# Splitting some expert-row gathers of the last token tile into two indirect DMAs, with the indices of the upper partitions copied down by the sync queue

A Trainium2 kernel in raw Bass, reviewed for correctness before it was run.

## The reference

~~~python
import math
import jax, jax.numpy as jnp
from jax import lax
import numpy as np
D_MODEL = 1024
BATCH = 1
SEQ = 512
DEPTH = 1
SB_HEADS = 8
SB_HEAD_DIM = 64
SB_WIDTH = SB_HEADS * SB_HEAD_DIM
SB_BLOCK = 128
GDN_HEADS = 4
GDN_HEAD_DIM = 128
GDN_WIDTH = GDN_HEADS * GDN_HEAD_DIM
GDN_CONV = 4
GDN_CHUNK = 64
D_MIX = SB_WIDTH + GDN_WIDTH
D_IN = 3 * SB_WIDTH + 4 * GDN_WIDTH + 2 * GDN_HEADS
PEER_HEADS = 8
PEER_NKEYS = 128
PEER_EXPERTS = PEER_NKEYS * PEER_NKEYS
PEER_DKEY = 256
PEER_HALF = PEER_DKEY // 2
PEER_TOPK = 16
PEER_TOKEN_BLOCK = 128
EPS = 1e-6
kernel_name = 'hybrid_stickbreak_gdn_peer'
def rms_norm(x, g):
    xf = x.astype(jnp.float32)
    y = xf * lax.rsqrt(jnp.mean(xf * xf, axis=-1, keepdims=True) + EPS)
    return (y * g.astype(jnp.float32)).astype(x.dtype)
def l2_normalize(x):
    return x * lax.rsqrt(jnp.sum(x * x, axis=-1, keepdims=True) + EPS)
def stick_breaking_attention(q, k, v):
    dtype = v.dtype
    q, k, v = (t.astype(jnp.float32) for t in (q, k, v))
    seq, head_dim = q.shape[2], q.shape[3]
    scale = head_dim ** -0.5
    outs = []
    for blk in range(seq // SB_BLOCK):
        start, end = blk * SB_BLOCK, (blk + 1) * SB_BLOCK
        z = jnp.einsum('bhqd,bhkd->bhqk', q[:, :, start:end], k[:, :, :end]) * scale
        causal = jnp.arange(end)[None, :] < (start + jnp.arange(SB_BLOCK))[:, None]
        log_keep = jnp.where(causal, jax.nn.log_sigmoid(-z), 0.0)
        rest = lax.cumsum(log_keep, axis=3, reverse=True) - log_keep
        weights = jnp.where(causal, jnp.exp(jax.nn.log_sigmoid(z) + rest), 0.0)
        outs.append(jnp.einsum('bhqk,bhkd->bhqd', weights, v[:, :, :end]))
    return jnp.concatenate(outs, axis=2).astype(dtype)
def causal_depthwise_conv(x, w):
    width, seq = w.shape[0], x.shape[1]
    xp = jnp.pad(x, ((0, 0), (width - 1, 0), (0, 0)))
    return sum(w[i] * xp[:, i:i + seq] for i in range(width))
def gated_delta_rule_chunked(q, k, v, g, beta):
    bsz, heads, seq, dk = q.shape
    dv = v.shape[-1]
    c = GDN_CHUNK
    n = seq // c
    q, k, v = (t.reshape(bsz, heads, n, c, -1) for t in (q, k, v))
    g = g.reshape(bsz, heads, n, c)
    beta = beta.reshape(bsz, heads, n, c)
    gc = lax.cumsum(g, axis=3)
    lower_incl = jnp.tril(jnp.ones((c, c), dtype=bool))
    lower_strict = jnp.tril(jnp.ones((c, c), dtype=bool), -1)
    diff = gc[..., :, None] - gc[..., None, :]
    decay_in = jnp.exp(jnp.where(lower_incl, diff, -jnp.inf))
    k_beta = k * beta[..., None]
    a_mat = jnp.where(lower_strict, jnp.einsum('bhnid,bhnjd->bhnij', k_beta, k) * decay_in, 0.0)
    eye = jnp.eye(c, dtype=q.dtype)
    t_inv = lax.linalg.triangular_solve(a_mat + eye, jnp.broadcast_to(eye, a_mat.shape),
                                        left_side=True, lower=True, unit_diagonal=True)
    u = jnp.einsum('bhnij,bhnjd->bhnid', t_inv, v * beta[..., None])
    w = jnp.einsum('bhnij,bhnjd->bhnid', t_inv, k_beta * jnp.exp(gc)[..., None])
    attn_intra = jnp.where(lower_incl, jnp.einsum('bhnid,bhnjd->bhnij', q, k) * decay_in, 0.0)
    q_dec = q * jnp.exp(gc)[..., None]
    k_dec = k * jnp.exp(gc[..., -1:] - gc)[..., None]
    chunk_decay = jnp.exp(gc[..., -1])
    def step(state, inp):
        q_c, k_c, u_c, w_c, a_c, d_c = inp
        v_new = u_c - jnp.einsum('bhcd,bhde->bhce', w_c, state)
        o_c = jnp.einsum('bhcd,bhde->bhce', q_c, state) + jnp.einsum('bhij,bhje->bhie', a_c, v_new)
        state = state * d_c[..., None, None] + jnp.einsum('bhcd,bhce->bhde', k_c, v_new)
        return state, o_c
    xs = tuple(jnp.moveaxis(t, 2, 0) for t in (q_dec, k_dec, u, w, attn_intra, chunk_decay))
    state0 = jnp.zeros((bsz, heads, dk, dv), dtype=q.dtype)
    _, o = lax.scan(step, state0, xs)
    return jnp.moveaxis(o, 0, 2).reshape(bsz, heads, seq, dv)
def gated_deltanet(qkv, z, a, b, conv_w, a_log, dt_bias, out_g):
    bsz, seq, _ = qkv.shape
    dtype = qkv.dtype
    f32 = jnp.float32
    qkv = jax.nn.silu(causal_depthwise_conv(qkv.astype(f32), conv_w.astype(f32)))
    qkv = qkv.reshape(bsz, seq, 3, GDN_HEADS, GDN_HEAD_DIM).transpose(2, 0, 3, 1, 4)
    q = l2_normalize(qkv[0]) * GDN_HEAD_DIM ** -0.5
    k = l2_normalize(qkv[1])
    v = qkv[2]
    beta = jax.nn.sigmoid(b.astype(f32)).transpose(0, 2, 1)
    g = (-jnp.exp(a_log.astype(f32)) * jax.nn.softplus(a.astype(f32) + dt_bias.astype(f32))).transpose(0, 2, 1)
    o = gated_delta_rule_chunked(q, k, v, g, beta)
    o = rms_norm(o.transpose(0, 2, 1, 3), out_g) * jax.nn.silu(
        z.astype(f32).reshape(bsz, seq, GDN_HEADS, GDN_HEAD_DIM))
    return o.reshape(bsz, seq, GDN_WIDTH).astype(dtype)
def peer_ffn(h, w_q, keys1, keys2, u_tab, v_tab):
    bsz, seq, d = h.shape
    tokens = bsz * seq
    hf = h.reshape(tokens, d)
    q = (hf @ w_q).astype(jnp.float32).reshape(tokens, PEER_HEADS, 2, PEER_HALF)
    s1 = jnp.einsum('thd,hnd->thn', q[:, :, 0], keys1.astype(jnp.float32))
    s2 = jnp.einsum('thd,hnd->thn', q[:, :, 1], keys2.astype(jnp.float32))
    v1, i1 = lax.top_k(s1, PEER_TOPK)
    v2, i2 = lax.top_k(s2, PEER_TOPK)
    cand_score = (v1[..., :, None] + v2[..., None, :]).reshape(tokens, PEER_HEADS, PEER_TOPK * PEER_TOPK)
    cand_id = (i1[..., :, None] * PEER_NKEYS + i2[..., None, :]).reshape(tokens, PEER_HEADS, PEER_TOPK * PEER_TOPK)
    top_score, pos = lax.top_k(cand_score, PEER_TOPK)
    expert_id = jnp.take_along_axis(cand_id, pos, axis=-1)
    gate = jax.nn.softmax(top_score, axis=-1)
    n_blocks = tokens // PEER_TOKEN_BLOCK
    sel = PEER_HEADS * PEER_TOPK
    xs = (hf.reshape(n_blocks, PEER_TOKEN_BLOCK, d),
          expert_id.reshape(n_blocks, PEER_TOKEN_BLOCK, sel),
          gate.reshape(n_blocks, PEER_TOKEN_BLOCK, sel))
    def block(args):
        xb, idb, gb = args
        u_sel = u_tab[idb].astype(jnp.float32)
        act = jax.nn.gelu(jnp.einsum('tkd,td->tk', u_sel, xb.astype(jnp.float32)), approximate=False)
        return jnp.einsum('tk,tkd->td', gb * act, v_tab[idb].astype(jnp.float32))
    y = lax.map(block, xs)
    return y.reshape(bsz, seq, d).astype(h.dtype)
def hybrid_layer(x, norm1_g, w_in, sb_q_norm_g, sb_k_norm_g, sb_out_norm_g, gdn_conv_w, gdn_a_log,
                 gdn_dt_bias, gdn_out_norm_g, w_out, norm2_g, peer_w_q, peer_keys1, peer_keys2,
                 peer_u, peer_v):
    bsz, seq, _ = x.shape
    h = rms_norm(x, norm1_g)
    proj = h @ w_in
    o1 = 3 * SB_WIDTH
    o2 = o1 + 3 * GDN_WIDTH
    o3 = o2 + GDN_WIDTH
    sb = proj[..., :o1].reshape(bsz, seq, 3, SB_HEADS, SB_HEAD_DIM)
    gdn_qkv = proj[..., o1:o2]
    gdn_z = proj[..., o2:o3]
    gdn_a = proj[..., o3:o3 + GDN_HEADS]
    gdn_b = proj[..., o3 + GDN_HEADS:]
    q = rms_norm(sb[:, :, 0], sb_q_norm_g).transpose(0, 2, 1, 3)
    k = rms_norm(sb[:, :, 1], sb_k_norm_g).transpose(0, 2, 1, 3)
    v = sb[:, :, 2].transpose(0, 2, 1, 3)
    sb_o = stick_breaking_attention(q, k, v).transpose(0, 2, 1, 3)
    sb_o = rms_norm(sb_o, sb_out_norm_g).reshape(bsz, seq, SB_WIDTH)
    gdn_o = gated_deltanet(gdn_qkv, gdn_z, gdn_a, gdn_b, gdn_conv_w, gdn_a_log, gdn_dt_bias, gdn_out_norm_g)
    x = x + jnp.concatenate([sb_o, gdn_o], axis=-1) @ w_out
    x = x + peer_ffn(rms_norm(x, norm2_g), peer_w_q, peer_keys1, peer_keys2, peer_u, peer_v)
    return x
def setup_inputs(seed: int = 0) -> dict:
    key = jax.random.key(seed)
    ks = jax.random.split(key, 17)
    f32 = jnp.float32
    L = DEPTH
    def nrm(k, shape, scale):
        return jax.random.normal(k, shape, f32) * scale
    def gain(k, shape):
        return 1.0 + 0.02 * jax.random.normal(k, shape, f32)
    dt = jnp.exp(jax.random.uniform(ks[8], (L, GDN_HEADS), f32, math.log(1e-3), math.log(1e-1)))
    return {
        'x': jax.random.normal(ks[0], (BATCH, SEQ, D_MODEL), f32),
        'norm1_g': gain(ks[1], (L, D_MODEL)),
        'w_in': nrm(ks[2], (L, D_MODEL, D_IN), D_MODEL ** -0.5),
        'sb_q_norm_g': gain(ks[3], (L, SB_HEAD_DIM)),
        'sb_k_norm_g': gain(ks[4], (L, SB_HEAD_DIM)),
        'sb_out_norm_g': gain(ks[5], (L, SB_HEAD_DIM)),
        'gdn_conv_w': nrm(ks[6], (L, GDN_CONV, 3 * GDN_WIDTH), GDN_CONV ** -0.5),
        'gdn_a_log': jnp.log(jax.random.uniform(ks[7], (L, GDN_HEADS), f32, 1.0, 16.0)),
        'gdn_dt_bias': dt + jnp.log(-jnp.expm1(-dt)),
        'gdn_out_norm_g': gain(ks[9], (L, GDN_HEAD_DIM)),
        'w_out': nrm(ks[10], (L, D_MIX, D_MODEL), D_MIX ** -0.5),
        'norm2_g': gain(ks[11], (L, D_MODEL)),
        'peer_w_q': nrm(ks[12], (L, D_MODEL, PEER_HEADS * PEER_DKEY), D_MODEL ** -0.5),
        'peer_keys1': nrm(ks[13], (L, PEER_HEADS, PEER_NKEYS, PEER_HALF), PEER_HALF ** -0.5),
        'peer_keys2': nrm(ks[14], (L, PEER_HEADS, PEER_NKEYS, PEER_HALF), PEER_HALF ** -0.5),
        'peer_u': nrm(ks[15], (L, PEER_EXPERTS, D_MODEL), D_MODEL ** -0.5),
        'peer_v': nrm(ks[16], (L, PEER_EXPERTS, D_MODEL), PEER_TOPK ** -0.5),
    }
def reference(x, norm1_g, w_in, sb_q_norm_g, sb_k_norm_g, sb_out_norm_g, gdn_conv_w, gdn_a_log,
              gdn_dt_bias, gdn_out_norm_g, w_out, norm2_g, peer_w_q, peer_keys1, peer_keys2,
              peer_u, peer_v):
    for layer in range(DEPTH):
        x = hybrid_layer(x, norm1_g[layer], w_in[layer], sb_q_norm_g[layer], sb_k_norm_g[layer],
                         sb_out_norm_g[layer], gdn_conv_w[layer], gdn_a_log[layer], gdn_dt_bias[layer],
                         gdn_out_norm_g[layer], w_out[layer], norm2_g[layer], peer_w_q[layer],
                         peer_keys1[layer], peer_keys2[layer], peer_u[layer], peer_v[layer])
    return x
_drawn_inputs = setup_inputs
def setup_inputs(seed=0):
    import zlib
    import numpy as np
    out = dict(_drawn_inputs(seed))
    spreads = {}
    factors = {'sb_q_norm_g': 5.552,
     'sb_k_norm_g': 6.448,
     'sb_out_norm_g': 3.399,
     'gdn_out_norm_g': 15.256,
     'norm2_g': 13.034}
    for name, (base, spread) in spreads.items():
        noise = np.random.default_rng([zlib.crc32(name.encode()), seed]).standard_normal(out[name].shape)
        drawn = base * np.exp(spread * noise) if base else spread * noise
        out[name] = __import__('jax').numpy.asarray(drawn.astype(out[name].dtype))
    for name, factor in factors.items():
        out[name] = (out[name] * factor).astype(out[name].dtype)
    return out
~~~

## The kernel before

This version passed the check below.

Parts that the change does not touch are left out, as marked.

~~~python
import math
from contextlib import ExitStack
import concourse.bass as bass
from concourse import mybir
ALU = mybir.AluOpType
ACT = mybir.ActivationFunctionType
AX = mybir.AxisListType
F32 = mybir.dt.float32
I32 = mybir.dt.int32
U32 = mybir.dt.uint32
P = 128
D = 1024
T = 512
NT = T // P
DC = D // P
SBH, SBD = 8, 64
SBW = SBH * SBD
GH, GD = 4, 128
GW = GH * GD
CONV = 4
EPS = 1e-6
COL_GQ, COL_Z = 3 * SBW, 3 * SBW + 3 * GW
COL_AB = COL_Z + GW
PH, NKEYS, HALF, TOPK = 8, 128, 128, 16
KEY_BITS = 7
NS = 2 * PH
SEL = PH * TOPK
NEG = -1.0e30
LOWEST = -3.0e38
NL = 7
KB = 256
GT = 2
NG = NT // GT
TG = GT * P
BLOCK_COL = {"gq": COL_GQ, "gk": COL_GQ + GW, "gv": COL_GQ + 2 * GW, "z": COL_Z,
             "sq": 0, "sk": SBW, "sv": 2 * SBW}
CHANNELS = ("gq", "gk", "gv")
BLOCKS = [["gk", "gq", "gv", "z", "sk", "sq", "sv"], ["sk", "sq", "sv", "gk", "gq", "gv", "z"]]
WCOLS = 256
NBLK = 2 * len(BLOCKS[0])
NUNIT = 2 * NBLK
WRING = [3, 2]
AT_ONCE = [4, 2, 1, 1]
def step_heads(t, i):
    n = AT_ONCE[t]
    return [i % 2 + 2 * (hh + n * (i // 2)) for hh in range(n)]
UH = 2
UK = UH * TOPK
NQ = P // UK
LAG = UK + 4
UNITS = NT * PH // UH
ZG, ZW = 36, 32
CHOOSE_AT, CHOOSE_EVERY = SEL - 20, 14
LINKS = 13
def link_places():
    at = {}
    first = {(i, h): (i - 1) * SEL + CHOOSE_AT + CHOOSE_EVERY * h for i in range(1, NT) for h in range(PH)}
    first.update({(0, h): 24 + CHOOSE_EVERY * (h - 3) for h in range(3, PH)})
    first[0, 2] = 9
    for choice, n in first.items():
        for link in range(LINKS):
            at.setdefault(n + link, []).append(choice + (link,))
    for link in range(LINKS):
        at.setdefault(1 + link // 2, []).append((0, 1, link))
    return at
LINK_AT = link_places()
CHOICES = [(0, 0)] + sorted({choice[:2] for links in LINK_AT.values() for choice in links})
SOFT_BEFORE = 8
WEIGH_BEFORE, WEIGH_AFTER = [UK - 4, UK - 3, UK - 2], [1, 2, 3]
PAIRS = 9 * UK
QUAD = 4
QUADS = (NT * SEL - PAIRS) // QUAD
QUAD_ROWS = 9
SINGLE = NT * SEL - QUAD
HEAD_SOFT = 6
SOFT = {UK * (k + 1) - SOFT_BEFORE: k for k in range(PAIRS // UK)}
def consumed():
    count, out = 0, {}
    for n in range(NT * SEL + LAG):
        k, j = divmod(n - LAG, UK)
        if 0 <= k < PAIRS // UK and j % NQ == NQ - 1:
            for jj in range(j - NQ + 1, j + 1):
                count += 1
                out["v", k * UK + jj] = count
        q = (n - QUAD_ROWS - PAIRS) // QUAD
        if (n - QUAD_ROWS) % QUAD == 0 and 0 <= q < QUADS:
            for j in range(QUAD):
                count += 1
                out["pair", PAIRS + QUAD * q + j] = count
    return out
CONSUMED = consumed()
PAIR_KB = [130 + 8 * a for a in range(9)] + [48 + 8 * a for a in range(4)] + [16 + 8 * a for a in range(4)] + [203]
def pair_slots():
    free = {}
    for a in range(5):
        free[13 + a] = max(CONSUMED["v", n] for n in range(PAIRS) if n % 10 in (2 * a, 2 * a + 1))
    out, turns = {}, [0] * len(PAIR_KB)
    for n in range(PAIRS, NT * SEL):
        p = n - PAIRS
        slot = p if p < 13 else min(free, key=free.get)
        turns[slot] += 1
        out[n] = slot, turns[slot], free.get(slot, 0)
        free[slot] = CONSUMED["pair", n]
    return out
PAIR_AT = pair_slots()
def spread(main, extra):
    out, j = [], 0
    for i, m in enumerate(main):
        out.append(m)
        want = len(extra) * (i + 1) // len(main)
        out += extra[j:want]
        j = want
    return out
def unit(g, u):
    b, k = divmod(u, 2)
    return BLOCKS[g][b // 2], b % 2, k
def unit_of(g, name, part, k):
    return 4 * BLOCKS[g].index(name) + 2 * part + k
def inverse(t):
    return [("bc", t, 0), ("kk", t, 0)] + [(kind, t, lv) for lv in range(NL) for kind in ("x", "y")]
def recur(t):
    return [("nw", t, 0), ("vn", t, 0), ("os", t, 0), ("st", t, 0), ("on", t, 0)]
def stick(tiles, ahead):
    steps = [(t, i) for t in tiles for i in range(SBH // AT_ONCE[t])]
    out = []
    for k in range(len(steps) + ahead + 1):
        for kind, behind in (("z", 0), ("r", ahead), ("o", ahead + 1), ("sp", 1)):
            if 0 <= k - behind < len(steps):
                out.append((kind,) + steps[k - behind])
    return out
STICKS = [step[1:] for tiles in ([0, 1], [2, 3]) for step in stick(tiles, 2) if step[0] == "z"]
def route(t):
    return [("h2T", t, 0), ("h2T", t, 1), ("q", t, 0), ("q", t, 1), ("s", t, 0), ("q", t, 2), ("s", t, 1),
            ("q", t, 3), ("s", t, 2), ("s", t, 3)]
def first_group():
# ... lines 136 to 147 left out
    for a, b in zip(inverse(0), inverse(1)):
        chains += [a, b]
    out = [("xsq", 0, 0), ("xsc", 0, 0)] + [("ht", 0, i) for i in range(DC)] + head + spread(late, chains)
    out += [("z", 0, 0), ("z", 0, 1), ("nw", 0, 0), ("sp", 0, 0), ("r", 0, 0), ("vn", 0, 0), ("sp", 0, 1), ("r", 0, 1),
            ("o", 0, 0), ("os", 0, 0), ("o", 0, 1), ("osn", 0, 0), ("on", 0, 0), ("nw", 1, 0), ("st", 0, 0),
# ... lines 153 to 160 left out
HELD = {("st", 1, 0): 1, ("add", 1, 0): 8, ("add", 1, 1): 8, ("n2", 1, 0): 8}
LAST_QUERIES = {26: ("q", 0, 3), 27: ("s", 0, 3), 28: ("q", 1, 2), 29: ("s", 1, 2), 30: ("q", 1, 3), 31: ("s", 1, 3)}
# ... lines 163 to 179 left out
SCALE_AT, BEGIN = 32, 40
DELTA = 143
LEVELS = DELTA + 8
RECUR = LEVELS + 4 * NL
MIXED = RECUR + 20
END = MIXED + 14
# ... lines 186 to 241 left out
def layer_kernel(nc, x, norm1_g, w_in, w_ab, sb_q_norm_g, sb_k_norm_g, sb_out_norm_g, gdn_conv_w, gdn_a_log,
                 gdn_dt_bias, gdn_out_norm_g, w_out, norm2_g, peer_w_q, keys_t, peer_u, peer_v, peer_uv, out):
    x_d = x[0].rearrange("(t p) d -> p t d", p=P)
    out_d = out[0].rearrange("(t p) d -> p t d", p=P)
# ... lines 246 to 248 left out
    BEFORE, AT = first_group(), places()
    ORDER = BEFORE + [step for n in sorted(AT) for step in AT[n]]
    USE, filled_so_far, turn = {}, [0] * 8, 0
    for step in ORDER:
        got = banks_of(step, turn)
        for slot, b in enumerate(got):
            filled_so_far[b] += 1
            USE[step + (slot,)] = (b, filled_so_far[b])
        turn += len(got) == 1 and step[0] not in ("kk", "x", "mk", "nw", "qk", "y", "mv", "vn", "os", "st", "z", "o")
    BEFORE_USES = {b: max(n for step, (bb, n) in USE.items() if bb == b) for b in range(8)}
    UNITS_DONE = [step for step in ORDER if step[0] == "proj" and unit(step[1], step[2])[0] in CHANNELS]
    NORMED = [step for step in ORDER if step[0] == "sn"]
    with ExitStack() as ctx:
        def sb(name, shape, dt=F32):
            return ctx.enter_context(nc.sbuf_tensor(name, shape, dt))
        def sem(name):
            return ctx.enter_context(nc.semaphore(name))
# ... lines 266 to 276 left out
        S = at(189, GH, P)
# ... lines 278 to 312 left out
        og_sq = [at(k, GW) for k in (205, 209, 184, 184)]
        osb_sq = [at(203, SBW), at(207, SBW), at(182, GT, SBW)]
        mixT = [at(k, DC, P) for k in (203, 207, 118, 118)]
        h2 = [at(102, D)] * (NT - 1) + [xs[:, 0]]
        w_out_s = [[at(48 + 4 * c, D) for c in range(DC)], [at(k, D) for k in (194.5, 198.5, 178, 110, 114, 162, 166, 170)]]
        w_q_h = [[at(k + 4 * c, NS * HALF // 2) for c in range(DC)] for k in (16, 138)]
        w_q_s = [at(138 + 8 * c, NS * HALF) for c in range(DC)]
        keysT = at(130, NS, NKEYS)
        UB, VB = 8, 10
        v_row = [at(16 + 4 * i if i < 8 else 203 + 4 * (i - 8), D) for i in range(VB)]
        u_row = [at(48 + 4 * i, D) for i in range(UB)]
        pair_row = [at(k, 2 * D) for k in PAIR_KB]
        FIRST = 8
        first_row = [at(k, D) for k in (122, 126, 174, 80, 84, 170, 178, 182)]
        EARLY, EARLY_AT = 8, 29
        zrows = [at(80, UK * ZG), at(84.5, UK * ZG)]
        eid = [at(89 + 0.5 * i, SEL).bitcast(U32) for i in range(2)]
        gates = [at(90 + 0.5 * i, SEL) for i in range(2)]
        dots, gel, wt = (at(91 + 0.5 * i, SEL) for i in range(3))
        eidT = [at(92.5 + 0.125 * i, UK).bitcast(U32) for i in range(2 * PH // UH)]
        wT = at(93.5, UK)
        top = at(94, 2, TOPK)
        topi = at(94.25, 2, TOPK).bitcast(U32)
        best, esum, erec = (at(94.5 + i * 0.0625, TOPK) for i in (0, 3, 4))
        ids = at(94.5625, 2 * TOPK)
        pos = at(95, TOPK).bitcast(U32)
        posk, code = at(95.0625, 2, TOPK).bitcast(U32), at(95.1875, 2, TOPK).bitcast(U32)
        rest = at(96, 2, NKEYS)
        cand, crest = at(97, TOPK * TOPK), at(98, TOPK * TOPK)
        differ = at(99, 2 * TOPK * TOPK).bitcast(U32).rearrange("p (a m n) -> p a m n", a=2, m=TOPK)
        g2b = at(106, D)
        diag_w = [at(106 + 2 * i, QUAD, P) for i in range(2)]
        quad_w = [at(94.8125 + 0.0625 * i, QUAD) for i in range(2)]
        qs = [at(110, NS, P), at(122, NS, P)]
        h2T = [at(k, DC, P) for k in (118, 182, 118, 118)]
        iota = sb("iota", [P, TOPK], U32)
        ident = sb("ident", [P, P])
        ones = sb("ones", [P, P])
        ntri_ge = sb("ntri_ge", [P, P])
        tri_gt = sb("tri_gt", [P, P])
        tri_le = sb("tri_le", [P, P])
        causal_add = sb("causal_add", [P, P])
        g1c = sb("g1c", [P, DC])
        sgc = sb("sgc", [P, 3])
        ggc = sb("ggc", [P, 1])
        cwc = sb("cwc", [P, 3 * GH, CONV])
        abc = sb("abc", [P, 2 * GH])
        st = sb("st", [P, 4, 32])
        quarter = st[:, 3, 32 - NQ:]
        ab = sb("ab", [P, NT, 2 * GH])
        gt = sb("gt", [P, 10, NT, GH])
        g_, beta, ngc, egc, nbe, ekd, etot, gt1, gt2, gt3 = (gt[:, i] for i in range(10))
        psum = ctx.enter_context(nc.psum_tensor("psum", [P, 8, 512], F32))
        bank = [psum[:, i] for i in range(8)]
        h2p = [psum[:, b:b + 2].rearrange("p a b -> p (a b)") for b in (4, 4, 4, 0)]
        y_bank = [(6, 7)] * (NT - 1) + [(2, 3)]
        u_in = [sem(f"u_in{i}") for i in range(UB)]
        v_in = [sem(f"v_in{i}") for i in range(VB)]
        first_in = [sem(f"first_in{i}") for i in range(FIRST)]
        pair_in = [sem(f"pair_in{i}") for i in range(len(PAIR_KB))]
        last_in = [sem(f"last_in{i}") for i in range(QUAD)]
        w_block_in = [[sem(f"w{g}{i}_in") for i in range(WRING[g])] for g in range(NG)]
        x_in = [sem(f"x{t}_in") for t in range(NT)]
        bank_full = [sem(f"bank{b}_full") for b in range(8)]
        bank_read = [sem(f"bank{b}_read") for b in range(8)]
        s = {n: sem(n) for n in (
            "ident_rdy", "consts", "g1_in", "par_in", "wab_in", "wout_in", "wo_part", "wq_in", "keys_in", "g2_in",
            "xss_rdy", "diag_rdy", "conv_done", "silu_done", "gsq_rdy", "rs_rdy", "gate_dve", "gate_act",
            "sq_rdy", "snorm", "qd_rdy", "decT_add", "dec_rdy", "s_rdy", "on_rdy", "osq_rdy", "osn_rdy",
            "l_rdy", "sp_rdy", "r_ps",
            "h2_rdy", "h2p_rdy", "e_out", "u_free", "v_free",
            "linked", "weighed", "gel_rdy", "z_clear", "e_head", "recip", "gel4", "scaled", "spread", "y_half", "y_out", "last_out", "stored")}
        def filled(kind, t, i=0, slot=0):
            b, n = USE[kind, t, i, slot]
            return bank_full[b], n
        def read(kind, t, i=0, slot=0):
            b, n = USE[kind, t, i, slot]
            return bank_read[b], n
        def bank_for(kind, t, i=0, slot=0):
            return bank[USE[kind, t, i, slot][0]]
        def heads(v):
            return v.rearrange("p (h i) -> p h i", h=GH)
        def half_of(v, lv, second):
            return v.rearrange("p (n two z) -> p n two z", two=2, z=1 << lv)[:, :, second]
        def halves_of(v, lv, second):
            return v.rearrange("p h (n two z) -> p (h n) two z", two=2, z=1 << lv)[:, :, second]
        def linked(t, h, link):
            return s["linked"], CHOICES.index((t, h)) * LINKS + link + 1
        def of(g):
            return slice(g * GT, (g + 1) * GT)
        def u_place(n):
            if n >= PAIRS:
                slot, turn_, _ = PAIR_AT[n]
                return pair_row[slot][:, 0:D], pair_in[slot], turn_
            if n < FIRST:
                return first_row[n], first_in[n], 1
            return u_row[n % UB], u_in[n % UB], (n - FIRST) // UB + 1
        def v_place(n):
            return v_row[n % VB], v_in[n % VB], n // VB + 1, CONSUMED["v", n - VB] if n >= VB else 0
        def unit_rows(j):
            group, place = j % NQ, j // NQ
            return group, place, group * (UK // NQ) + place
        pars = [(cwc[:], gdn_conv_w),
                (abc[:, 0:GH], gdn_a_log[0].partition_broadcast(P)),
# ... lines 417 to 423 left out
        def _(sp):
            def w_block(g, b):
                block_ = BLOCK_COL[BLOCKS[g][b // 2]] // WCOLS + b % 2
                slot = b % WRING[g]
                if b >= WRING[g]:
                    sp.wait_ge(*filled("proj", g, 2 * (b - WRING[g]) + 1))
                sp.dma_start(wbuf[g][slot], w_in[block_]).then_inc(w_block_in[g][slot], 16)
            for t in range(GT):
                sp.dma_start(xs[:, t], x_d[:, t]).then_inc(x_in[t], 16)
# ... lines 433 to 451 left out
            for half in range(2):
                for c in range(DC):
                    sp.dma_start(w_q_h[half][c], w_q_d[:, c, half * NS // 2 * HALF:(half + 1) * NS // 2 * HALF]).then_inc(s["wq_in"], 16)
            sp.dma_start(keysT, keys_t[0].rearrange("a d n -> d a n")).then_inc(s["keys_in"], 16)
            sp.wait_ge(*filled("os", 0))
            sp.dma_start(g2b, norm2_g[0].partition_broadcast(P)).then_inc(s["g2_in"], 16)
            sp.wait_ge(*filled("q", 1, 3))
            for b in range(NBLK):
                w_block(1, b)
            sp.wait_ge(*filled("ss", 1, 1))
            sp.dma_start(w_out_s[1][2], w_out_d[:, 2]).then_inc(s["wout_in"], 16)
            for t in range(GT, NT):
                sp.wait_ge(*filled("y", t, NL - 1))
                sp.wait_ge(*read("qk", t))
            for c in (3, 4):
                sp.dma_start(w_out_s[1][c], w_out_d[:, c]).then_inc(s["wout_in"], 16)
            sp.wait_ge(*filled("mk", 3))
            sp.wait_ge(*filled("mv", 3))
            for c in range(5, DC):
                sp.dma_start(w_out_s[1][c], w_out_d[:, c]).then_inc(s["wout_in"], 16)
            sp.wait_ge(*filled("os", 3))
            for c in (0, 1):
                sp.dma_start(w_out_s[1][c], w_out_d[:, c]).then_inc(s["wout_in"], 16)
            sp.wait_ge(*read("st", 3))
            sp.wait_ge(s["on_rdy"], NT)
            for c in (0, 1, 2, 6):
                sp.dma_start(w_q_s[c], w_q_d[:, c]).then_inc(s["wq_in"], 16)
            sp.wait_ge(*filled("mix", 3, 1))
            sp.dma_start(keysT, keys_t[0].rearrange("a d n -> d a n")).then_inc(s["keys_in"], 16)
            sp.wait_ge(*filled("wo", 3, 1))
            for c in (3, 4, 5, 7):
                sp.dma_start(w_q_s[c], w_q_d[:, c]).then_inc(s["wq_in"], 16)
            for i in range(NT):
                for half in range(2 if i < NT - 1 else 1):
                    cols = slice(half * 512, (half + 1) * 512)
                    sp.wait_ge(s["y_out"], 2 * i + half + 1)
                    for q in range(NQ):
                        sp.dma_start(out_d[q * UK:(q + 1) * UK, i, cols], xs[q::NQ, i, cols]).then_inc(s["stored"], 16)
            sp.wait_ge(s["stored"], 16 * 2 * NQ * NT)
        @block.gpsimd
        def _(pool):
            pool.memset(ones[:], 1.0)
            pool.drain()
            def tri(dst, src, op, base, cm, step, fill):
                return pool.affine_select(out=dst, in_=src, compare_op=op, fill=fill, base=base,
                                          pattern=[[step, P]], channel_multiplier=cm)
            tri(ident[:], ones[:], ALU.is_equal, 0, 1, -1, 0.0).then_inc(s["ident_rdy"], 1)
            pool.memset(nones, -1.0)
            pool.memset(sb_mask, 0.0)
            pool.memset(causal_add[:], 0.0)
            pool.memset(lv_mask, 1.0)
            pool.memset(halo, 0.0)
            pool.drain()
            tri(ntri_ge[:], nones, ALU.is_ge, 0, 1, -1, 0.0)
            tri(tri_gt[:], ones[:], ALU.is_gt, 0, 1, -1, 0.0)
            tri(tri_le[:], ones[:], ALU.is_ge, 0, -1, 1, 0.0)
            tri(causal_add[:], causal_add[:], ALU.is_ge, 0, -1, 1, NEG)
            tri(sb_mask, sb_mask, ALU.is_gt, 0, -1, 1, NEG)
            pool.affine_select(out=quarter, in_=ones[:, 0:NQ], compare_op=ALU.is_ge, fill=0.0, base=0,
                               pattern=[[-UK, NQ]], channel_multiplier=1)
            for lv in range(NL):
                z = 1 << lv
                n = P // (2 * z)
                m = lv_mask[:, lv].rearrange("p (b h z) -> p b h z", b=n, h=2)
                pool.memset(m[:, :, 1], 0.0)
                pool.drain()
# ... lines 518 to 529 left out
            def gather_u(i, c):
                n = i * SEL + c
                if c % TOPK == 0:
                    pool.wait_ge(*linked(i, c // TOPK, 11))
                if n == 0:
                    pool.wait_ge(*filled("o", 1, SBH // AT_ONCE[1] - 1))
# ... lines 536 to 544 left out
                elif n == FIRST + UB - 1:
                    pool.wait_ge(*filled("wo", 1, 1))
                if n >= FIRST + UB:
                    pool.wait_ge(s["u_free"], n - UB + 1)
                row, landed, _ = u_place(n)
                pool.indirect_dma_start(row, None, u_d, bass.IndirectOffsetOnAxis(ap=eid[i % 2][:, c:c + 1], axis=0)
                                        ).then_inc(landed, 16)
            def gather_v(k, j):
                n = k * UK + j
                at_ = unit_rows(j)[2]
                if j == 0:
                    pool.wait_ge(*linked(k * UH // PH, k * UH % PH + UH - 1, 12))
                row, landed, _, free = v_place(n)
                if free > 0:
                    pool.wait_ge(s["v_free"], free)
                pool.indirect_dma_start(row, None, v_d,
                                        bass.IndirectOffsetOnAxis(ap=eidT[k % (2 * PH // UH)][:, at_:at_ + 1], axis=0)
                                        ).then_inc(landed, 16)
            def gather_pair(n):
                i, c = divmod(n, SEL)
                slot, _, free = PAIR_AT[n]
                if c % TOPK == 0:
                    pool.wait_ge(*linked(i, c // TOPK, 11))
                if n == PAIRS:
                    pool.wait_ge(*filled("s", NT - 1, 3))
                elif n == PAIRS + 1:
                    pool.wait_ge(*filled("q", NT - 1, 3))
                elif 9 <= n - PAIRS < 13:
                    pool.wait_ge(s["u_free"], PAIRS - UB + 2 * (n - PAIRS - 9) + 2)
                if free:
                    pool.wait_ge(s["v_free"], free)
                which = bass.IndirectOffsetOnAxis(ap=eid[i % 2][:, c:c + 1], axis=0)
                if n < SINGLE:
                    pool.indirect_dma_start(pair_row[slot], None, peer_uv, which).then_inc(pair_in[slot], 16)
                else:
                    pool.indirect_dma_start(pair_row[slot][:, 0:D], None, u_d, which).then_inc(pair_in[slot], 16)
            for n in range(NT * SEL):
                if n >= PAIRS:
                    gather_pair(n)
                else:
                    gather_u(*divmod(n, SEL))
                if n == UK // 2:
                    pool.memset(zrows[0], 0.0)
                    pool.memset(zrows[1], 0.0).then_inc(s["z_clear"], 1)
                if n == EARLY_AT:
                    pool.wait_ge(*filled("q", 1, 1))
                if EARLY_AT <= n < EARLY_AT + EARLY:
                    gather_v(*divmod(n - EARLY_AT, UK))
                if LAG + EARLY <= n < LAG + PAIRS:
                    gather_v(*divmod(n - LAG, UK))
            for n in range(SINGLE, NT * SEL):
                i, c = divmod(n, SEL)
                pool.indirect_dma_start(pair_row[PAIR_AT[n][0]][:, D:2 * D], None, v_d,
                                        bass.IndirectOffsetOnAxis(ap=eid[i % 2][:, c:c + 1], axis=0)
                                        ).then_inc(last_in[n - SINGLE], 16)
        @block.tensor
        def _(pe):
            def claim(kind, t, i=0, slot=0):
                b, n = USE[kind, t, i, slot]
                if n > 1:
                    pe.wait_ge(bank_read[b], n - 1)
                return bank[b]
            def project(g, u):
                name, part, k = unit(g, u)
                slot, b = u // 2 % WRING[g], u // 2
                ps = claim("proj", g, u)
                if k == 0:
                    pe.wait_ge(w_block_in[g][slot], 16 * (b // WRING[g] + 1))
                w = wbuf[g][slot]
                for dc in range(DC):
                    if u == 0:
# ... lines 616 to 864 left out
            def load_y(i):
                if 0 < i < NT - 1:
                    pe.wait_ge(s["y_out"], 2 * i)
                else:
                    for b in y_bank[i]:
# ... lines 870 to 874 left out
            def rows(k, j):
                if j == 0:
                    pe.wait_ge(s["weighed"], 6 * (k + 1))
                last = k % (SEL // UK) == SEL // UK - 1 and j + NQ == UK
                for half, jj in [(half, jj) for half in range(2) for jj in range(j, j + NQ)]:
# ... lines 880 to 891 left out
                    elif last and jj == j + NQ - 1:
                        mm.then_inc(s["y_half"], 1)
            def quad_rows(q):
                pe.wait_ge(s["spread"], q + 1)
                for j in range(QUAD):
                    n = PAIRS + QUAD * q + j
                    i, c = divmod(n, SEL)
                    if n >= SINGLE:
                        pe.wait_ge(last_in[n - SINGLE], 16)
                    row = pair_row[PAIR_AT[n][0]]
                    for half in range(2):
                        mm = pe.matmul(bank[y_bank[i][half]], diag_w[q % 2][:, j], row[:, D + half * 512:D + (half + 1) * 512],
                                       start=False, stop=c == SEL - 1, skip_group_check=True)
                        if half == 0 and c == SEL - 1:
                            mm.then_inc(s["y_half"], 1)
                    mm.then_inc(s["v_free"], 1)
            pe.wait_ge(s["ident_rdy"], 1)
# ... lines 909 to 925 left out
        def _(act):
# ... lines 927 to 996 left out
            def step_(kind, t, i):
# ... lines 998 to 1090 left out
                elif kind == "q":
                    act.wait_ge(*filled("q", t, i))
                    if t >= 2:
                        act.wait_ge(*linked(t - 2, PH - 1, 3))
                    elif t == 1 and i == 0:
                        act.wait_ge(s["u_free"], 2)
# ... lines 1097 to 1102 left out
            def soft(k):
                v = gates[k * UK // SEL % 2][:, k * UK % SEL:k * UK % SEL + UK]
                act.wait_ge(*linked(k * UH // PH, k * UH % PH + UH - 1, 7))
                act.activation(v, v, ACT.Exp).then_inc(s["e_out"], 1)
            def finish(i):
                for half in range(2):
                    if half:
                        act.wait_ge(s["v_free"], SEL * (i + 1))
                    else:
                        act.wait_ge(s["y_half"], i + 1)
                    act.copy(xs[:, i, half * 512:(half + 1) * 512], bank[y_bank[i][half]]).then_inc(s["y_out"], 1)
            def load_h2(i):
                act.wait_ge(s["h2_rdy"], i + 1)
# ... lines 1116 to 1123 left out
            def gelu(k):
                c = slice(k % (SEL // UK) * UK, (k % (SEL // UK) + 1) * UK)
                act.wait_ge(s["u_free"], (k + 1) * UK)
                act.activation(gel[:, c], dots[:, c], ACT.Gelu).then_inc(s["gel_rdy"], 1)
            def soft_head(hp):
                i, c = divmod(PAIRS + TOPK * hp, SEL)
                v = gates[i % 2][:, c:c + TOPK]
                act.preload_act_table_set("natural_log_exp_and_others")
                act.wait_ge(*linked(i, c // TOPK, 7))
                act.activation(v, v, ACT.Exp, accum_out=esum[:, 4 + hp % 4:5 + hp % 4]).then_inc(s["e_head"], 1)
                act.preload_act_table_set("gelu_and_others")
            def gelu_quad(q):
                n = PAIRS + QUAD * q
                c = n % SEL
                act.wait_ge(s["u_free"], n + QUAD)
                act.activation(gel[:, c:c + QUAD], dots[:, c:c + QUAD], ACT.Gelu).then_inc(s["gel4"], 1)
            def spread_quad(q):
                act.wait_ge(s["scaled"], q + 1)
                if q >= 2:
                    act.wait_ge(s["v_free"], CONSUMED["pair", PAIRS + QUAD * (q - 1) - 1])
                for j in range(QUAD):
                    ins = act.activation(diag_w[q % 2][:, j], swap, ACT.Copy, scale=quad_w[q % 2][:, j:j + 1])
                ins.then_inc(s["spread"], 1)
            for step in BEFORE:
                step_(*step)
# ... lines 1149 to 1172 left out
            spread_quad(QUADS - 1)
            act.wait_ge(s["y_half"], NT)
            act.copy(xs[:, NT - 1, 0:512], bank[y_bank[NT - 1][0]]).then_inc(s["y_out"], 1)
            act.wait_ge(s["last_out"], 1)
            for q in range(NQ):
                act.dma_start(out_d[q * UK:(q + 1) * UK, NT - 1, 512:1024], xs[q::NQ, NT - 1, 512:1024]).then_inc(s["stored"], 16)
        @block.vector
        def _(dve):
            def rsqrt(dst, v, n, add):
# ... lines 1182 to 1184 left out
                dve.drain()
                dve.tensor_scalar(dst.bitcast(I32), w.bitcast(I32), 1, None, ALU.arith_shift_right)
                dve.drain()
                dve.tensor_scalar(dst.bitcast(I32), dst.bitcast(I32), -1.0, float(0x5F3759DF), ALU.mult, ALU.add)
# ... lines 1189 to 1196 left out
            def scale_x(g):
# ... lines 1198 to 1209 left out
                for k in range(GT):
                    ins = dve.tensor_scalar(diag[g][:, k], ident[:], xsc[:, n + k:n + k + 1], None, ALU.mult)
                ins.then_inc(s["diag_rdy"], 1)
            def conv_unit(g, u):
# ... lines 1214 to 1224 left out
                dve.drain()
                dve.tensor_scalar(c, r[:, 0:TG], w[:, 0:1], None, ALU.mult)
                if g == 0:
                    dve.tensor_copy(halo[:, ch], r[:, TG:TG + CONV - 1])
# ... lines 1229 to 1232 left out
            def gate_steps(g, i):
# ... lines 1234 to 1243 left out
                elif i == 1:
                    dve.wait_ge(s["gate_act"], 2 * g + 1)
                    dve.drain()
                    dve.scalar_tensor_tensor(gt1[:, tiles], gt1[:, tiles], 0.0, gt2[:, tiles], ALU.max, ALU.add)
                    dve.tensor_scalar(gt3[:, tiles], gt3[:, tiles], 1.0, None, ALU.add)
                    dve.tensor_scalar(nea, ea, -1.0, None, ALU.mult)
                    dve.drain()
                    dve.reciprocal(beta[:, tiles], gt3[:, tiles])
# ... lines 1252 to 1265 left out
            def lengths(g, i):
# ... lines 1267 to 1273 left out
                if i:
                    dve.tensor_scalar(dst, dst, GD ** -0.5, None, ALU.mult)
                    dve.drain()
                    dve.tensor_tensor(rq2[:, of(g)], rq[:, of(g)], rq[:, of(g)], ALU.mult)
                    dve.drain()
                dve.engine_nop().then_inc(s["rs_rdy"], 1)
            def norm_heads(v, sq, extra):
# ... lines 1281 to 1290 left out
                if extra != 1.0:
                    dve.tensor_scalar(rs, rs, extra, None, ALU.mult)
                    dve.drain()
                return dve.tensor_tensor(v, v, rs.unsqueeze(2).to_broadcast([P, n, SBD]), ALU.mult)
# ... lines 1295 to 1391 left out
            def norm2(t):
                xt = xs[:, t]
                if t == NT - 1:
                    dve.wait_ge(s["stored"], 16 * 2 * NQ)
                elif t >= 1:
                    dve.wait_ge(s["h2p_rdy"], t)
# ... lines 1398 to 1437 left out
            def choose(t, h, link):
                c = slice(h * TOPK, (h + 1) * TOPK)
                scores = [qs[t % 2][:, 2 * h + a] for a in range(2)]
                into_id = eid[t % 2]
                if link == 0:
                    dve.wait_ge(*read("s", t, h // 2))
                else:
                    dve.wait_ge(*linked(t, h, link - 1))
                if link == 0:
                    for a in range(2):
# ... lines 1448 to 1467 left out
                elif link == 7:
                    dve.max_index(pos[:, 8:16], best[:, 8:16], crest)
                    ins = dve.tensor_scalar(gates[t % 2][:, c], best, best[:, 0:1], None, ALU.subtract)
                elif link == 8:
                    dve.tensor_scalar(posk[:, 0], pos, 4, KEY_BITS, ALU.logical_shift_right, ALU.logical_shift_left)
# ... lines 1473 to 1482 left out
                else:
                    ins = dve.engine_nop()
                    if h % UH == UH - 1 and t * SEL + h * TOPK < PAIRS:
                        k = (t * PH + h) // UH
                        if k >= 2 * PH // UH:
                            dve.wait_ge(s["v_free"], (k - 2 * PH // UH + 1) * UK)
                        ins = dve.transpose(eidT[k % (2 * PH // UH)], into_id[:, (h - UH + 1) * TOPK:(h + 1) * TOPK])
                ins.then_inc(s["linked"], 1)
            def weigh(k, link):
                c = slice(k * UK % SEL, k * UK % SEL + UK)
# ... lines 1493 to 1495 left out
                else:
                    dve.wait_ge(s["weighed"], 6 * k + link)
                if link == 0:
                    ins = dve.tensor_reduce(esum[:, 0:UH], v, AX.X, ALU.add)
# ... lines 1500 to 1503 left out
                elif link == 3:
                    dve.wait_ge(s["gel_rdy"], k + 1)
                    ins = dve.tensor_tensor(wt[:, c].rearrange("p (h k) -> p h k", h=UH), gel[:, c].rearrange("p (h k) -> p h k", h=UH), v,
                                            ALU.mult)
                elif link == 4:
                    ins = dve.transpose(wT, wt[:, c])
                else:
                    if k >= 2:
                        dve.wait_ge(s["v_free"], (k - 1) * UK)
                    else:
                        dve.wait_ge(s["z_clear"], 1)
                    ins = dve.tensor_tensor(zrows[k % 2].rearrange("p (g x) -> p g x", x=ZG)[:, :, 0:NQ].rearrange("p (a b) x -> p a b x", a=NQ),
                                            wT.rearrange("p (a b) -> p a b", a=NQ).unsqueeze(3).to_broadcast([P, NQ, UK // NQ, NQ]),
                                            quarter.unsqueeze(1).unsqueeze(1).to_broadcast([P, NQ, UK // NQ, NQ]), ALU.mult)
                ins.then_inc(s["weighed"], 1)
            def weigh_head(hp):
                dve.wait_ge(s["e_head"], hp + 1)
                dve.reciprocal(erec[:, 4 + hp % 4:5 + hp % 4], esum[:, 4 + hp % 4:5 + hp % 4]).then_inc(s["recip"], 1)
            def scale_quad(q):
                n = PAIRS + QUAD * q
                i, c = divmod(n, SEL)
                hp = (n - PAIRS) // TOPK
                dve.wait_ge(s["gel4"], q + 1)
                dve.wait_ge(s["recip"], hp + 1)
                if q >= 2:
                    dve.wait_ge(s["spread"], q - 1)
                dve.scalar_tensor_tensor(quad_w[q % 2], gel[:, c:c + QUAD], erec[:, 4 + hp % 4:5 + hp % 4], gates[i % 2][:, c:c + QUAD],
                                         ALU.mult, ALU.mult).then_inc(s["scaled"], 1)
            dve.memset(S, 0.0).then_inc(s["s_rdy"], 1)
            for step in BEFORE:
# ... lines 1534 to 1559 left out
            dve.wait_ge(s["v_free"], NT * SEL)
            dve.tensor_copy(xs[:, NT - 1, 512:1024], bank[y_bank[NT - 1][1]]).then_inc(s["last_out"], 1)
_OUTS = ((1, T, D), "float32")
def kernel(**inputs):
# ... lines 1564 to 1573 left out
    keys = _np.stack([a.pop("peer_keys1")[0], a.pop("peer_keys2")[0]], 1)
    a["peer_uv"] = _np.concatenate([a["peer_u"][0], a["peer_v"][0]], 1)
    a["keys_t"] = keys.reshape(1, NS, NKEYS, HALF).transpose(0, 1, 3, 2)
    nc = _bacc.Bacc("TRN2", target_bir_lowering=False, num_devices=1, dynamic_dma_scratch_size=8192)
    arrays, args = {}, []
    for name in ("x", "norm1_g", "w_in", "w_ab", "sb_q_norm_g", "sb_k_norm_g", "sb_out_norm_g", "gdn_conv_w", "gdn_a_log",
                 "gdn_dt_bias", "gdn_out_norm_g", "w_out", "norm2_g", "peer_w_q", "keys_t", "peer_u", "peer_v", "peer_uv"):
        v = _np.ascontiguousarray(a[name])
        arrays[f"in_{name}"] = v
        args.append(nc.dram_tensor(f"in_{name}", v.shape, _mybir.dt.from_np(v.dtype), kind="ExternalInput").ap())
    out = nc.dram_tensor("out_0", _OUTS[0], _mybir.dt.from_np(_np.dtype(_OUTS[1])), kind="ExternalOutput").ap()
# ... lines 1585 to 1588 left out
~~~

## The change

For 28 of the last tile's paired gathers (four per head, heads 0 to 6), the 128-row indirect DMA becomes one over the first 121 or 126 partitions and one over the remaining 7 or 2. The indices for the second part sit on high partitions of `eid`, so SP first copies them to partition 0 of a small double-buffered tile `low_id`, and Pool waits on `low_in` before using them. Slot turn counts grow by two for a split row, so consumers still wait for all 128 partitions. The aim is a different spread of the gather traffic over the DMA engines at the end of the kernel, with the same data gathered.

~~~diff
--- before.py
+++ after.py
@@ -72,8 +72,9 @@
 QUADS = (NT * SEL - PAIRS) // QUAD
 QUAD_ROWS = 9
 SINGLE = NT * SEL - QUAD
 HEAD_SOFT = 6
+PARTED = {(NT - 1) * SEL + TOPK * h + 8 + j: 126 if j else 121 for h in range(PH - 1) for j in range(4)}
 SOFT = {UK * (k + 1) - SOFT_BEFORE: k for k in range(PAIRS // UK)}
 def consumed():
     count, out = 0, {}
     for n in range(NT * SEL + LAG):
@@ -97,9 +98,9 @@
     out, turns = {}, [0] * len(PAIR_KB)
     for n in range(PAIRS, NT * SEL):
         p = n - PAIRS
         slot = p if p < 13 else min(free, key=free.get)
-        turns[slot] += 1
+        turns[slot] += 2 if n in PARTED else 1
         out[n] = slot, turns[slot], free.get(slot, 0)
         free[slot] = CONSUMED["pair", n]
     return out
 PAIR_AT = pair_slots()
@@ -341,8 +342,9 @@
         cand, crest = at(97, TOPK * TOPK), at(98, TOPK * TOPK)
         differ = at(99, 2 * TOPK * TOPK).bitcast(U32).rearrange("p (a m n) -> p a m n", a=2, m=TOPK)
         g2b = at(106, D)
         diag_w = [at(106 + 2 * i, QUAD, P) for i in range(2)]
+        low_id = [at(94.9375 + 0.03125 * i, 8).bitcast(U32) for i in range(2)]
         quad_w = [at(94.8125 + 0.0625 * i, QUAD) for i in range(2)]
         qs = [at(110, NS, P), at(122, NS, P)]
         h2T = [at(k, DC, P) for k in (118, 182, 118, 118)]
         iota = sb("iota", [P, TOPK], U32)
@@ -380,9 +382,9 @@
             "xss_rdy", "diag_rdy", "conv_done", "silu_done", "gsq_rdy", "rs_rdy", "gate_dve", "gate_act",
             "sq_rdy", "snorm", "qd_rdy", "decT_add", "dec_rdy", "s_rdy", "on_rdy", "osq_rdy", "osn_rdy",
             "l_rdy", "sp_rdy", "r_ps",
             "h2_rdy", "h2p_rdy", "e_out", "u_free", "v_free",
-            "linked", "weighed", "gel_rdy", "z_clear", "e_head", "recip", "gel4", "scaled", "spread", "y_half", "y_out", "last_out", "stored")}
+            "linked", "weighed", "gel_rdy", "z_clear", "e_head", "recip", "gel4", "scaled", "spread", "low_in", "y_half", "y_out", "last_out", "stored")}
         def filled(kind, t, i=0, slot=0):
             b, n = USE[kind, t, i, slot]
             return bank_full[b], n
         def read(kind, t, i=0, slot=0):
@@ -480,9 +482,24 @@
             sp.dma_start(keysT, keys_t[0].rearrange("a d n -> d a n")).then_inc(s["keys_in"], 16)
             sp.wait_ge(*filled("wo", 3, 1))
             for c in (3, 4, 5, 7):
                 sp.dma_start(w_q_s[c], w_q_d[:, c]).then_inc(s["wq_in"], 16)
+            def low_ids(h):
+                sp.wait_ge(*linked(NT - 1, h, 11))
+                if h >= 2:
+                    last_ = (NT - 1) * SEL + TOPK * (h - 2) + 11
+                    sp.wait_ge(pair_in[PAIR_AT[last_][0]], 16 * PAIR_AT[last_][1])
+                for n in PARTED:
+                    if n // TOPK == (NT - 1) * PH + h:
+                        low, c = P - PARTED[n], n % SEL
+                        sp.dma_start(low_id[h % 2][0:low, c % 8:c % 8 + 1], eid[(NT - 1) % 2][P - low:, c:c + 1]).then_inc(s["low_in"], 16)
             for i in range(NT):
+                if i == NT - 2:
+                    low_ids(0)
+                    low_ids(1)
+                if i == NT - 1:
+                    for h in range(2, PH - 1):
+                        low_ids(h)
                 for half in range(2 if i < NT - 1 else 1):
                     cols = slice(half * 512, (half + 1) * 512)
                     sp.wait_ge(s["y_out"], 2 * i + half + 1)
                     for q in range(NQ):
@@ -573,9 +590,17 @@
                     pool.wait_ge(s["u_free"], PAIRS - UB + 2 * (n - PAIRS - 9) + 2)
                 if free:
                     pool.wait_ge(s["v_free"], free)
                 which = bass.IndirectOffsetOnAxis(ap=eid[i % 2][:, c:c + 1], axis=0)
-                if n < SINGLE:
+                if n in PARTED:
+                    up = PARTED[n]
+                    first, low = eid[i % 2][0:up, c:c + 1], low_id[c // TOPK % 2][0:P - up, c % 8:c % 8 + 1]
+                    pool.wait_ge(s["low_in"], 64 * (c // TOPK + 1))
+                    pool.indirect_dma_start(pair_row[slot][0:up], None, peer_uv, bass.IndirectOffsetOnAxis(ap=first, axis=0)
+                                            ).then_inc(pair_in[slot], 16)
+                    pool.indirect_dma_start(pair_row[slot][up:], None, peer_uv, bass.IndirectOffsetOnAxis(ap=low, axis=0)
+                                            ).then_inc(pair_in[slot], 16)
+                elif n < SINGLE:
                     pool.indirect_dma_start(pair_row[slot], None, peer_uv, which).then_inc(pair_in[slot], 16)
                 else:
                     pool.indirect_dma_start(pair_row[slot][:, 0:D], None, u_d, which).then_inc(pair_in[slot], 16)
             for n in range(NT * SEL):
~~~

## The check

The check is the build for the chip, then a run in the instruction-level simulator with its race detector on. The run must end, and the outputs must be finite and agree with the reference within bounds. The ways it can end:

A. it passes
B. a data race: two accesses to the same memory (SBUF, PSUM or DRAM) that nothing orders, a PSUM bank conflict among them
C. a semaphore race: a wait that different increments can meet, or an increment or clear that is not ordered with a wait and can change what the wait sees
D. deadlock or hang: instructions wait on each other for ever, whether the build finds the cycle, the simulator stops, or the run times out
E. NaN or inf turns up in an output or on the way
F. wrong values: finite, but they differ from the reference by more than the check allows
G. a read of memory that was never written or still holds another tile's data, or an access out of bounds
H. the build refuses the kernel: no space, an operand or instruction that the hardware rules do not allow, or a check of the builder such as low-precision accumulation
I. the chip stops the program with an error

## The review, before the run

**Slot counts.** A split row sends two increments of 16 to `pair_in[slot]`. `turns[slot] += 2 if n in PARTED else 1` raises the recorded turn to match. `u_place` returns that turn, so a consumer waiting at 16 times it sees both parts. The two writes cover disjoint partitions (`[0:up]` and `[up:]`), after the same `v_free` wait as before. `PARTED` runs from 392 to 491, all above `PAIRS` = 288 and below `SINGLE` = 508. Safe.

**Space and indices.** `low_id` occupies 94.9375 to 95.0 KB. `quad_w` ends at 94.890625 and `pos` starts at 95, so it is clear of the buffers shown. Writer and reader agree: column `c % 8` = j, buffer h % 2, and 7 rows for j = 0, otherwise 2. Every word read has been written. Both sides are 4-byte U32. Safe.

**`eid` read by SP.** `sp.wait_ge(*linked(NT - 1, h, 11))` is the condition Pool already uses before gathering that head. Tile 3 is the last, so nothing overwrites those columns. Safe.

**Reuse of `low_id`.** Head h overwrites what head h-2 used. SP waits explicitly only for the j = 3 gather. For j = 0 to 2 an order can come through DVE. Link 11 of head h stands at place 375 + 14h, and those rows are 360 + 16h + j. At h = 6 that is 456 to 458 against 459. If dot n is issued at place n, DVE has already waited for them. The loop is not shown, and the margin is one place.

**Deadlock.** `low_ids(0)` and `low_ids(1)` need DVE at places 375 and 389; their gathers are 392 and 408. Heads 2 to 6 also need tile 2's `y_out`, which depends on rows up to 383, while the first gather they feed is 424. `low_ids(6)` needs row 459 and feeds row 488. No cycle appears, and DVE waits only for tile 0's stores.

**`low_in`: least trust.** Each head issues four independent DMAs, each adding 16 to one shared semaphore. Pool waits with `pool.wait_ge(s["low_in"], 64 * (c // TOPK + 1))`. That identifies head h's copies only if head h+1's copies cannot add to the semaphore before all of head h's have landed.

For head 0, Pool waits for 64 at n = 392. SP issues head 1's four copies after `linked(3, 1, 11)`, which DVE reaches at place 389. That requires rows up to about 389, not Pool's wait at 392. SP itself never waits for `low_in`. Three copies of head 0 plus one of head 1 therefore also make 64, and a late copy of head 0 could be read stale or unwritten.

The same gap exists later. `low_ids(2)` waits for row 395, which orders it after head 0's wait. It is not ordered after head 1's wait at 408, since link 11 of head 2 comes at place 403. Double buffering lets two heads be in flight, but there is one counter rather than one per buffer.

The Trainium skill's page "DMA: Bandwidth & Descriptors" says completion is not FIFO per issuing engine and gives this case: a later DMA's increments can fill an earlier wait, so each in-flight slot needs its own semaphore. The kernel follows that rule with `x_in`, `first_in`, `last_in` and `pair_in`. In simulated time head 0's copies probably land well before head 1's are issued, so the values would be right. A detector that works from ordering should still object.

**Second suspicion.** SP's new wait on `pair_in` can run after the next gather into that slot is issued, since PE frees the slot independently of SP. That gather starts only after the earlier total was reached, so it cannot satisfy the wait falsely, though a strict rule could still object.

**Numerics.** The gathered bytes are unchanged. The remaining way to pass is a detector that treats one queue's DMA completions as ordered.

A 0.32, B 0.07, C 0.51, D 0.03, E 0.005, F 0.02, G 0.02, H 0.02, I 0.005

Forecast: C.

## The result

The version failed with a semaphore race.

~~~text
SemaphoreRace: SP (I-208) increments semaphore 217:low_in from 64 to 80 and is not ordered after Pool (I-3059)'s wait for it >= 64, which can be met by SP (I-203) (incremented it to 16), SP (I-204) (incremented it to 32), SP (I-205) (incremented it to 48), SP (I-206) (incremented it to 64) and also by SP (I-204) (incremented it to 32), SP (I-205) (incremented it to 48), SP (I-206) (incremented it to 64) and this update: on hardware the wait may pass after either.
~~~

## The repair

A later version passed the same check. Against the failing version:

~~~diff
--- before.py
+++ after.py
@@ -377,19 +377,19 @@
         x_in = [sem(f"x{t}_in") for t in range(NT)]
         bank_full = [sem(f"bank{b}_full") for b in range(8)]
         bank_read = [sem(f"bank{b}_read") for b in range(8)]
         s = {n: sem(n) for n in (
             "ident_rdy", "consts", "g1_in", "par_in", "wab_in", "wout_in", "wo_part", "wq_in", "keys_in", "g2_in",
             "xss_rdy", "diag_rdy", "conv_done", "silu_done", "gsq_rdy", "rs_rdy", "gate_dve", "gate_act",
             "sq_rdy", "snorm", "qd_rdy", "decT_add", "dec_rdy", "s_rdy", "on_rdy", "osq_rdy", "osn_rdy",
             "l_rdy", "sp_rdy", "r_ps",
             "h2_rdy", "h2p_rdy", "e_out", "u_free", "v_free",
-            "linked", "weighed", "gel_rdy", "z_clear", "e_head", "recip", "gel4", "scaled", "spread", "low_in", "y_half", "y_out", "last_out", "stored")}
+            "linked", "weighed", "gel_rdy", "z_clear", "e_head", "recip", "gel4", "scaled", "spread", "low_even", "low_odd", "y_half", "y_out", "last_out", "stored")}
         def filled(kind, t, i=0, slot=0):
             b, n = USE[kind, t, i, slot]
             return bank_full[b], n
         def read(kind, t, i=0, slot=0):
             b, n = USE[kind, t, i, slot]
             return bank_read[b], n
         def bank_for(kind, t, i=0, slot=0):
             return bank[USE[kind, t, i, slot][0]]
         def heads(v):
@@ -485,19 +485,19 @@
                 sp.dma_start(w_q_s[c], w_q_d[:, c]).then_inc(s["wq_in"], 16)
             def low_ids(h):
                 sp.wait_ge(*linked(NT - 1, h, 11))
                 if h >= 2:
                     last_ = (NT - 1) * SEL + TOPK * (h - 2) + 11
                     sp.wait_ge(pair_in[PAIR_AT[last_][0]], 16 * PAIR_AT[last_][1])
                 for n in PARTED:
                     if n // TOPK == (NT - 1) * PH + h:
                         low, c = P - PARTED[n], n % SEL
-                        sp.dma_start(low_id[h % 2][0:low, c % 8:c % 8 + 1], eid[(NT - 1) % 2][P - low:, c:c + 1]).then_inc(s["low_in"], 16)
+                        sp.dma_start(low_id[h % 2][0:low, c % 8:c % 8 + 1], eid[(NT - 1) % 2][P - low:, c:c + 1]).then_inc(s["low_odd" if h % 2 else "low_even"], 16)
             for i in range(NT):
                 if i == NT - 2:
                     low_ids(0)
                     low_ids(1)
                 if i == NT - 1:
                     for h in range(2, PH - 1):
                         low_ids(h)
                 for half in range(2 if i < NT - 1 else 1):
                     cols = slice(half * 512, (half + 1) * 512)
@@ -588,19 +588,19 @@
                     pool.wait_ge(*filled("q", NT - 1, 3))
                 elif 9 <= n - PAIRS < 13:
                     pool.wait_ge(s["u_free"], PAIRS - UB + 2 * (n - PAIRS - 9) + 2)
                 if free:
                     pool.wait_ge(s["v_free"], free)
                 which = bass.IndirectOffsetOnAxis(ap=eid[i % 2][:, c:c + 1], axis=0)
                 if n in PARTED:
                     up = PARTED[n]
                     first, low = eid[i % 2][0:up, c:c + 1], low_id[c // TOPK % 2][0:P - up, c % 8:c % 8 + 1]
-                    pool.wait_ge(s["low_in"], 64 * (c // TOPK + 1))
+                    pool.wait_ge(s["low_odd" if c // TOPK % 2 else "low_even"], 64 * (c // TOPK // 2 + 1))
                     pool.indirect_dma_start(pair_row[slot][0:up], None, peer_uv, bass.IndirectOffsetOnAxis(ap=first, axis=0)
                                             ).then_inc(pair_in[slot], 16)
                     pool.indirect_dma_start(pair_row[slot][up:], None, peer_uv, bass.IndirectOffsetOnAxis(ap=low, axis=0)
                                             ).then_inc(pair_in[slot], 16)
                 elif n < SINGLE:
                     pool.indirect_dma_start(pair_row[slot], None, peer_uv, which).then_inc(pair_in[slot], 16)
                 else:
                     pool.indirect_dma_start(pair_row[slot][:, 0:D], None, u_d, which).then_inc(pair_in[slot], 16)
             for n in range(NT * SEL):
~~~

## Why

**The lines.** Each `low_ids(h)` on SP issues four copies of index columns into `low_id[h % 2]`, and each ends in `.then_inc(s["low_in"], 16)`. All seven heads add to this one semaphore. Pool, before each split gather, runs `pool.wait_ge(s["low_in"], 64 * (c // TOPK + 1))`. The total 64 is meant to say that head 0's four columns have landed. It says so only if nothing else can have added to `low_in` before those four have landed.

**What lies between the two heads.** SP calls `low_ids(0)` and `low_ids(1)` back to back under `if i == NT - 2:`. Between their copies stands only head 1's `sp.wait_ge(*linked(NT - 1, h, 11))`, because the wait on `pair_in` is under `if h >= 2`. SP never waits for `low_in`. Link 11 of head 1 is at place 256 + 108 + 14 + 11 = 389. Head 0's split rows are 392 to 395. Nothing printed makes that link depend on Pool having passed its wait at one of those rows, and the detector found no such order.

**The message.** The values give the count. I-203 to I-206 take `low_in` to 16, 32, 48 and 64, so they are the first four increments, head 0's columns for j = 0 to 3. I-208 takes it from 64 to 80, the fifth increment, so it is the first copy of head 1. Only head 0's rows wait for 64, so Pool's I-3059 is one of those waits; which of the four rows it serves is not shown.

The wait can be met by the first four. It can also be met by I-204, I-205, I-206 and I-208, with I-203 still in flight. I-203 carries the seven index words that row 392 reads from `low_id[0]`. In that case a wait for 64 does not protect row 392's second gather, the one that takes its indices from `low_id[0]`; the first takes them from `eid`.

**The repair.** It changes three places: the semaphore names, the `then_inc` and the wait. `low_in` becomes `low_even` and `low_odd`, one for each half of the double buffer, and Pool waits for `64 * (c // TOPK // 2 + 1)`. Head 1's copies now add to `low_odd` and cannot help to reach head 0's 64 on `low_even`.

The next head to add to `low_even` is head 2. It first waits on `pair_in` for row 384 + 11 = 395, head 0's last split row. Pool issues that gather after its four waits for 64, so head 2's increments are ordered after them. Heads 3 to 6 follow in the same way on rows 411, 427, 443 and 459. Even heads wait for 64, 128, 192 and 256, and odd heads for 64, 128 and 192, which matches four copies of 16 each.

This cures the fault. Each total can now be reached only by the copies it stands for, and the existing `pair_in` wait, written for reuse of `low_id`, supplies the order that the counters need. All three edits are necessary to it.

**What was not at fault.** The doubled slot turns, the split at 121 or 126 partitions, the placement of `low_id`, and SP's wait on `pair_in` for j = 3 only are identical in the version that passed.

**Not settled.** The message reports one pair. Head 2's copies against head 1's wait for 128 look open in the same way, since SP waits before them for tile 2's `y_out`, which needs rows up to 383, for row 395 and for a link at place 403, while head 1's rows are 408 to 411. No run above shows that pair reported. Whether the failing version's values would have been right is also not shown.

## On a chip

It could do harm: the Trainium skill's page "DMA: Bandwidth & Descriptors" says that completions on one issuing engine are not FIFO, and reports stale reads on trn2 when two DMAs in flight shared a semaphore. By that page's rule a HWDGE copy of 7 or 2 rows has 9 or 14 of its 16 increments written at once, so head 0's four copies and head 1's first two can bring 51 + 23 = 74 before any data lands, and Pool could then gather with stale or unwritten indices. This needs head 0's copies still in flight when head 1's, released by a link 14 places later in DVE's order, are issued; how often that happens is not run.

## The review in hindsight

The review named the fault and chose the right letter. The step that decided it was to ask what SP waits for between the copies of head 0 and head 1. It found only `linked(3, 1, 11)`, at place 389 against Pool's wait at row 392, and noted that "SP itself never waits for `low_in`". From there "Three copies of head 0 plus one of head 1 therefore also make 64" is the alternative that the tool prints.

It also saw why head 2 is different, since `low_ids(2)` waits for row 395. The repair rests on exactly that order. Its remark "one counter rather than one per buffer" is the repair in short.

The second suspicion, SP's late wait on `pair_in`, and the margin of one place in the reuse of `low_id` were left open. Both lines are unchanged in the version that passed, so neither was a fault for this check. The 0.32 for passing rested on a detector that treats one queue's DMA completions as ordered; the message shows that it does not.

## What to carry to other kernels

When a buffer becomes a double buffer filled by DMA, check that each half has its own semaphore. With one shared counter, write down for each wait which later increments may already be issued, and look for the line that holds them back until the waiter has passed or the counted increments have landed, or for another wait that already proves those landed. Program order on the issuing queue is not such a line; a wait by the issuer on something the consumer does after its own wait is one, and in the repair the existing wait on `pair_in` served for that.
